# A change to a kernel

A Trainium2 kernel in raw Bass. Each change is traced through the code before it is run; then its result is given, and at the end why.

## The inputs

From the reference program:

~~~python
D_MODEL = 1024
BATCH = 1
SEQ = 256
DEPTH = 1
RWKV_WIDTH = D_MODEL // 2
RWKV_HEAD = 64
RWKV_HEADS = RWKV_WIDTH // RWKV_HEAD
DECAY_RANK = 64
AAA_RANK = 64
GATE_RANK = 128
RWKV_SPLITS = (RWKV_WIDTH, 2 * RWKV_WIDTH, 3 * RWKV_WIDTH,
               3 * RWKV_WIDTH + DECAY_RANK, 3 * RWKV_WIDTH + DECAY_RANK + AAA_RANK)
N_RWKV_COLS = 3 * RWKV_WIDTH + DECAY_RANK + AAA_RANK + GATE_RANK
LNX_EPS = 64e-5
S5_WIDTH = D_MODEL // 2
S5_GROUP = 16
S5_GROUPS = S5_WIDTH // S5_GROUP
S5_STATE = 64
STEP_MIN = 1e-3
STEP_MAX = 1e-1
N_IN_COLS = N_RWKV_COLS + S5_WIDTH + 2 * D_MODEL
D_FF = 256 * ((8 * D_MODEL // 3 + 255) // 256)
CONV_WIDTH = 3
NORM_EPS = 1e-6
DEPTH_2 = 2
CTX_LEN = 256
GRID_W = 64
GLA_HEADS = 4
GLA_KEY = D_MODEL // 2
GLA_VAL = D_MODEL
GLA_DK = GLA_KEY // GLA_HEADS
GLA_DV = GLA_VAL // GLA_HEADS
GLA_GATE_RANK = 16
GLA_TAU = 16.0
GLA_CHUNK = 64
MLA_HEADS = D_MODEL // 128
MLA_Q_RANK = 3 * D_MODEL // 8
MLA_KV_RANK = D_MODEL // 4
MLA_NOPE = 128
def setup_inputs(seed=0):
    out = dict(first_inputs(seed))
    for name, value in second_inputs(seed + 1).items():
        if name != "x":
            out[name + "_2"] = value
    return out
def setup_inputs(seed=0):
    import zlib
    import numpy as np
    out = dict(_drawn_inputs(seed))
    spreads = {}
    factors = {'b_gate': 8.0,
     'rwkv_w2': 8.0,
     'rwkv_lnx_b': 4.528,
     's5_a_re': 8.0,
     's5_b_glu': 8.0,
     'ffn_conv_b': 3.477,
     'ctx_2': 8.0,
     'c_ctx_2': 8.0,
     'b_ada_2': 6.305,
     'b_in_2': 8.0,
     'gla_wa_f_2': 8.0,
     'gla_ba_f_2': 44.443,
     'gla_wa_b_2': 8.0,
     'gla_ba_b_2': 33.67,
     'gla_norm_g_2': 8.0,
     'mla_q_norm_2': 8.0,
     'mla_kv_norm_2': 8.0,
     'mla_wuq_2': 8.0,
     'mla_wukv_2': 6.327,
     'mla_wo_2': 6.447,
     'conv_dw_2': 2.856,
     'conv_db_2': 8.0,
     'conv_ln_g_2': 35.404,
     'conv_ln_b_2': 64.0,
     'ffn_db_2': 8.0}
    for name, (base, spread) in spreads.items():
        noise = np.random.default_rng([zlib.crc32(name.encode()), seed]).standard_normal(out[name].shape)
        drawn = base * np.exp(spread * noise) if base else spread * noise
        out[name] = __import__('jax').numpy.asarray(drawn.astype(out[name].dtype))
    for name, factor in factors.items():
        out[name] = (out[name] * factor).astype(out[name].dtype)
    return out
~~~

## The kernel

This version passes the check below. Parts that the changes do not touch are left out, as marked.

~~~python
from contextlib import ExitStack
import numpy as np
import concourse.bass as bass
from concourse import mybir
P = 128
F32 = mybir.dt.float32
U32 = mybir.dt.uint32
ALU = mybir.AluOpType
ACT = mybir.ActivationFunctionType
AX_X = mybir.AxisListType.X
D = 1024
DT = D // P
TX = 256
# ... lines 14 to 25 left out
FT = FF1 // P
LAYERS = 2
# ... lines 28 to 34 left out
IN0 = dict(q=0, k=512, v=1024, r=2048, f=3072, b=3088, cq=3104, ckv=3488, kr=3744, ca=3808, cg=4832, gate=5856)
# ... lines 36 to 45 left out
RING = 6
WARM = 12
SLAB = 8
# ... lines 49 to 51 left out
def swapped(n):
    out = []
    for c in range(64):
        axis, half, f = c // 32, (c // 16) % 2, c % 16
# ... lines 56 to 67 left out
def shape_tables():
# ... lines 69 to 99 left out
    part = np.zeros((P, P))
    part[[64 * e + s for e in range(2) for s in swapped(64)], np.arange(P)] = 1
    return one, np.concatenate(mats + masks + [rope, twice.astype(np.float32), part.astype(np.float32)], 1)
ONE_NAMES = ["ident", "blk64", "low16 up16", "lowoff id64", "up64 upd64", "strips"]
# ... lines 104 to 149 left out
class Ffn:
    def __init__(self, tag, l, up, down, n, src, ready, z, zz, u, turns, down_turns, wsum, part):
        self.tag, self.l, self.up, self.down, self.hn, self.src, self.ready = tag, l, up, down, n // 2, src, ready
        self.z, self.zz, self.u, self.turns, self.down_turns, self.wsum, self.part = z, zz, u, turns, down_turns, wsum, part
    def key(self, m):
        return (self.tag, "up", m)
    def down_key(self, q):
        return (self.tag, "dn", q // len(DOWN), q % len(DOWN))
    def cols(self, c):
# ... lines 159 to 170 left out
        self.hn, self.wsum, self.part, self.seq = hn, wsum, part, seq
    def before(self, key, back=1):
# ... lines 173 to 176 left out
        self.sem, self.table, self.n = sem, table, 0
    def step(self, name=None):
        self.n += 1
        if name is not None:
            self.table[name] = (self.sem, self.n)
        return 1
def build(nc, t_in, out, known):
    table, stream, slab_last, job_of, slab_at = {}, [], {}, {}, {}
    ctx = ExitStack()
    with ctx:
        total = 53200
        sb = ctx.enter_context(nc.sbuf_tensor("sb", [P, total], F32))
        ps = ctx.enter_context(nc.psum_tensor("ps", [P, BANKS, 512], F32))
        sem = lambda n: ctx.enter_context(nc.semaphore(n))
        vector_steps, scalar_steps, pool_steps = sem("vector_steps"), sem("scalar_steps"), sem("pool_steps")
        tensor_jobs = sem("tensor_jobs")
        slab_loaded = [sem(f"slab_loaded{i}") for i in range(RING)]
        loaded = {n: sem("loaded_" + n) for n in ("x0", "x1", "par", "one", "rows1", "s5", "two0", "two1", "rowsl0", "rowsl1", "cond", "ctx")}
# ... lines 195 to 213 left out
        C = {n: one[:, i, :] for i, n in enumerate(ONE_NAMES)}
# ... lines 215 to 217 left out
        mod = alloc(LAYERS, 48, 2)
        X = alloc(DT, 512)
        eps_col = alloc(4)
        q_bias = alloc(LAYERS, 4)
        coef = alloc(LAYERS * 2, 2 * DT, 2)
        cond = alloc(DT, CONDW)
        base_top = top[0]
        def pc(key, i=0, n=1):
# ... lines 226 to 229 left out
        T, A, V, G = (Steps(x, table) for x in "TAVG")
        def step_of(step):
            if not known:
                return tensor_jobs, 1
            return names[known[step][0]], known[step][1]
        def at(step):
            return step_of(step)[1]
# ... lines 237 to 305 left out
        ffn1 = Ffn("f1", 0, "ffn_w_up", "ffn_w_down", TX, h, ("V", ("n3", "n", DT - 1)),
# ... lines 307 to 310 left out
        H = alloc(DT, 512)
# ... lines 312 to 328 left out
        S = alloc(2, GH, GDV)
# ... lines 330 to 339 left out
        Y = sb[:, b2_mark + 4864:b2_mark + 8960].rearrange("p (a b) -> p a b", b=512)
# ... lines 341 to 367 left out
        lnS = alloc(512)
        lnq = alloc(2, 512)
        gtc = alloc(DT, 512)
# ... lines 371 to 412 left out
        def open_job(key, hold=False):
            while jobs[0] % BANKS in held:
                jobs[0] += 1
            b = jobs[0] % BANKS
            jobs[0] += 1
            if hold:
                held.add(b)
            if b in bank_job:
                pe.wait_ge(*step_of(("free", bank_job[b])))
            bank_job[b] = key
            job_of[key] = b
            return ps[:, b, :]
        open_slabs = []
        def close_job(key):
            for s in open_slabs:
                slab_last[s] = ("job", key)
            open_slabs.clear()
            return T.step(("job", key))
# ... lines 431 to 435 left out
        def tile(name, l, r0, c):
            i = len(stream)
            stream.append((name, l, r0, c))
            s = i // SLAB
            if i % SLAB == 0:
                pe.wait_ge(slab_loaded[s % RING], 16 * (s // RING + 1))
            if i % SLAB == SLAB - 1:
                open_slabs.append(s)
            return ring[:, s % RING, i % SLAB, :]
        def tile4(name, l, r0, c):
# ... lines 446 to 450 left out
            first = tile(name, l, r0, c)
# ... lines 452 to 475 left out
        def v_block_sums(key, buf, free):
# ... lines 477 to 481 left out
            half = lambda s, q: ring[:, s % RING, 4 * q:4 * q + 4, :]
# ... lines 483 to 494 left out
            part_product(b, a11, src(0, 0), True).then_inc(tensor_jobs, T.step(("job", (key, "P1"))))
# ... lines 496 to 501 left out
            part_product(c, sums[0], turn(0), True).then_inc(tensor_jobs, T.step(("job", (key, "P5"))))
            pe.wait_ge(vector_steps, at(("S2", key)))
            pe.wait_ge(scalar_steps, at(("P1", key)))
            part_product(b, sums[1], turn(1), False).then_inc(tensor_jobs, T.step(("job", (key, "P6"))))
            a = open_job((key, "a"))[:, 0:hn]
            part_product(a, a12, src(1, 0), True).then_inc(tensor_jobs, T.step(("job", (key, "a"))))
            pe.wait_ge(vector_steps, at(("S3", key)))
            pe.wait_ge(scalar_steps, at(("P6", key)))
            part_product(b, a21, turn(2), False).then_inc(tensor_jobs, T.step(("job", (key, "P7"))))
            pe.wait_ge(vector_steps, at(("S4", key)))
            pe.wait_ge(scalar_steps, at(("P5", key)))
            part_product(c, sums[2], src(1, 1), False).then_inc(tensor_jobs, T.step(("job", (key, "c"))))
# ... lines 514 to 531 left out
            act.wait_ge(tensor_jobs, at(("job", (key, name))))
# ... lines 533 to 537 left out
            act.wait_ge(tensor_jobs, at(("job", (key, "b"))))
# ... lines 539 to 546 left out
            ve.wait_ge(tensor_jobs, at(("job", (key, "a"))))
# ... lines 548 to 551 left out
            ve.wait_ge(tensor_jobs, at(("job", (key, "c"))))
# ... lines 553 to 562 left out
        def t_pair(g, key, s, name, l, c1, c2, ready=None, first=False, product=part_product):
# ... lines 564 to 570 left out
            product(b, a11, src(0, 0), True).then_inc(tensor_jobs, T.step(("job", (key, "P1"))))
# ... lines 572 to 577 left out
            product(c, sums[0], turn(0), True).then_inc(tensor_jobs, T.step(("job", (key, "P5"))))
            pe.wait_ge(vector_steps, at(("S2", key)))
            pe.wait_ge(scalar_steps, at(("P1", key)))
            product(b, sums[1], turn(1), False).then_inc(tensor_jobs, T.step(("job", (key, "P6"))))
            a = open_job((key, "a"))[:, 0:hn]
            product(a, a12, src(1, 0), True).then_inc(tensor_jobs, T.step(("job", (key, "a"))))
            pe.wait_ge(vector_steps, at(("S3", key)))
            pe.wait_ge(scalar_steps, at(("P6", key)))
            product(b, a21, turn(2), False).then_inc(tensor_jobs, T.step(("job", (key, "P7"))))
            pe.wait_ge(vector_steps, at(("S4", key)))
            pe.wait_ge(scalar_steps, at(("P5", key)))
            product(c, sums[2], src(1, 1), False).then_inc(tensor_jobs, T.step(("job", (key, "c"))))
# ... lines 590 to 606 left out
        def a_pair_part(g, key, i, scale=1.0, bias=None):
            name, bk, read = UP_PARTS[i]
            old = g.before(key)
            act.wait_ge(tensor_jobs, at(("job", (key, name))))
# ... lines 611 to 619 left out
        def v_pair_parts(g, key, dst, scale=1.0, view=lambda x: x, then=None):
# ... lines 621 to 626 left out
                    ve.wait_ge(tensor_jobs, at(("job", (key, job))))
# ... lines 628 to 661 left out
                        ins.then_inc(tensor_jobs, T.step(("job", (f.tag, "dn", p, bk))))
# ... lines 663 to 677 left out
        def v_down_parts(f, p, dst, store=None, first_done=None):
            if p == 0:
                down_sums(f, 1)
            for q in (3 * p + 2, 3 * p + 3):
                if q < 12:
                    down_sums(f, q)
            got = {n_: ((f.tag, "dn", p, bk), x) for n_, bk, x in DOWN_BANKS}
            def ps_of(n_):
                key, x = got[n_]
                ve.wait_ge(tensor_jobs, at(("job", key)))
                return bank(key)[:, x * f.hn:(x + 1) * f.hn]
            def done(bk):
                table[("free", (f.tag, "dn", p, bk))] = ("V", V.n)
            def add(to, a, b):
                ve.wait_ge(vector_steps, V.n)
                ve.tensor_tensor(to, a, b, ALU.add).then_inc(vector_steps, V.step())
            def block(m, c, a, b, bk):
                add(dst(2 * p + m, c), a, b)
                table[(f.tag, "C", 2 * p + m, c)] = ("V", V.n)
                done(bk)
                if store is not None:
                    store(2 * p + m, c)
            p1, u = f.part[:, 0, :], f.part[:, 1, :]
            src = ps_of("P1")
            ve.wait_ge(vector_steps, V.n)
            ve.tensor_copy(p1, src).then_inc(vector_steps, V.step())
            block(0, 0, p1, ps_of("P2"), "A")
            add(u, p1, ps_of("P6"))
            add(p1, u, ps_of("P5"))
            block(0, 1, p1, ps_of("P3"), "C")
            if first_done is not None:
                first_done()
            add(u, u, ps_of("P7"))
            done("D")
            block(1, 1, u, ps_of("P5"), "B")
            block(1, 0, u, ps_of("P4"), "E")
            if p < 3:
                down_sums(f, 3 * p + 4)
        def project(key, name, l, ms, kt, rhs, n, ready=None):
            o = open_job(key)
            for i, c in enumerate(ms):
                for k in range(kt):
                    if ready is not None and i == 0:
                        pe.wait_ge(*step_of(ready(k)))
                    w = tile(name, l, k * P, c)
# ... lines 723 to 728 stand in the diff
                pe.wait_ge(*step_of(ready(k)))
                for j, (key, ms) in enumerate(jobs_):
                    for i, c in enumerate(ms):
                        w = tile(name, l, k * P, c)
                        ins = pe.matmul(o[j][:, i * n:(i + 1) * n], w, rhs(k), start=(k == 0 and i == 0), stop=(k == kt - 1), skip_group_check=True)
                        slab_done(ins, k == kt - 1)
                    if k == kt - 1:
                        ins.then_inc(tensor_jobs, T.step(("job", key)) if j < len(jobs_) - 1 else close_job(key))
        def bank(key):
            return ps[:, job_of[key], :]
        def ones_sum(key, src, kt, n, stat="ones"):
# ... lines 740 to 743 left out
        def a_norm(tag, src, ready=None):
            for k in range(DT):
                if ready is not None:
                    act.wait_ge(*step_of(ready(k)))
                act.activation(tmp8[:, k, :], src[:, k, :], ACT.Square).then_inc(scalar_steps, A.step((tag, "sq", k)))
            a_rstd(tag)
        def both_tables():
            act.add_instruction(mybir.InstLoadActFuncSet(name=nc.get_next_instruction_name(), engine=mybir.EngineType.Activation, act_func_set_id=LN_EXP_SET))
        def a_rstd(tag):
            both_tables()
            act.wait_ge(tensor_jobs, at(("job", (tag, "ms"))))
# ... lines 755 to 767 left out
        def v_norm(tag, src, dst, gain, resid=None):
# ... lines 769 to 778 left out
            ve.tensor_tensor(resid[:, k, :], resid[:, k, :], dst[:, k, :], ALU.add).then_inc(vector_steps, V.step((tag, "res", k)))
        def t_proj1(which, js):
            for j in js:
                c = (NRW if which == "u" else 0) + 2 * j * P
                project((which, j), "w_in", 0, [c, c + P], DT, lambda k: h[:, k, :], TX,
                        ready=(lambda k: ("n1", "n", k)) if (which, j) == ("u", 0) else None)
# ... lines 785 to 790 left out
                act.wait_ge(tensor_jobs, at(("job", (which, j))))
                act.copy(dst, bank((which, j)).rearrange("p (a b) -> p a b", b=TX)).then_inc(scalar_steps, A.step(("free", (which, j))))
        def a_gate1(j):
            act.wait_ge(tensor_jobs, at(("job", ("g", j))))
# ... lines 795 to 811 left out
                    act.wait_ge(tensor_jobs, at(("job", (n, j))))
# ... lines 813 to 816 left out
                act.wait_ge(tensor_jobs, at(("job", ("zg", j))))
# ... lines 818 to 829 left out
            act.wait_ge(tensor_jobs, at(("job", ("ss", 1))))
# ... lines 831 to 881 left out
                ve.wait_ge(tensor_jobs, at(("job", ("ss", j))))
# ... lines 883 to 911 left out
                ve.wait_ge(tensor_jobs, at(("job", ("bo", j))))
# ... lines 913 to 932 left out
                    act.wait_ge(tensor_jobs, at(("job", ("tr", n, tt))))
# ... lines 934 to 937 left out
        CHAIN = [("N2", "NdT", "Nd", "A"), ("N2T", "Nd", "NdT", "A"), ("Y", "N2", "Y", "V+"), ("N4", "N2T", "N2", "A"),
# ... lines 939 to 960 left out
                    ve.wait_ge(tensor_jobs, at(("job", ("gr", n, e))))
# ... lines 962 to 992 left out
        def a_chain(s, e):
            res, lh, rh, who = CHAIN[s]
            act.wait_ge(tensor_jobs, at(("job", ("ch", s, e))))
            act.copy(flat(mats(e, res)), bank(("ch", s, e))).then_inc(scalar_steps, A.step(("free", ("ch", s, e))))
            table[("m", s, e)] = table[("free", ("ch", s, e))]
        def v_chain(s, e):
            res, lh, rh, who = CHAIN[s]
            ve.wait_ge(tensor_jobs, at(("job", ("ch", s, e))))
# ... lines 1001 to 1003 left out
                ve.tensor_tensor(flat(mats(e, res)), flat(mats(e, res)), o, ALU.add).then_inc(vector_steps, V.step(("free", ("ch", s, e))))
# ... lines 1005 to 1038 left out
                act.wait_ge(tensor_jobs, at(("job", ("w", e))))
# ... lines 1040 to 1043 left out
                act.wait_ge(tensor_jobs, at(("job", ("tat", q))))
# ... lines 1045 to 1049 left out
                act.wait_ge(tensor_jobs, at(("job", ("u0", e))))
# ... lines 1051 to 1056 left out
        def t_serial():
            pe.wait_ge(scalar_steps, at(("free", ("u0", 1))))
            for c in range(4):
# ... lines 1060 to 1080 left out
                if c:
                    for m in range(RT):
                        pe.matmul(o[:, m * 64:(m + 1) * 64], ST[:, c, m, :], r4["Rt"][:, m, c * 64:(c + 1) * 64], start=(m == 0), stop=False,
                                  skip_group_check=True)
                for m in range(RT):
                    u = 4 * tt + m
                    for e, out_ in enumerate(HALVES):
                        y_ = o[out_, m * 64:(m + 1) * 64]
                        pe.matmul(y_, tm["v"][rows, tt, hcols(2 * m + e)], mats(e, "rk")[rows, u, :], start=(c == 0 and m == 0), stop=False,
                                  skip_group_check=True)
                    for e, out_ in enumerate(HALVES):
                        y_ = o[out_, m * 64:(m + 1) * 64]
                        ins = pe.matmul(y_, solved(c)[:, hcols(2 * m + e)], mats(e, "rb")[rows, u, :], start=False, stop=True,
                                        skip_group_check=True)
# ... lines 1095 to 1103 left out
                    ve.wait_ge(tensor_jobs, at(("job", ("us", c))))
# ... lines 1105 to 1107 left out
                    ve.wait_ge(tensor_jobs, at(("job", ("su", c))))
# ... lines 1109 to 1119 left out
                act.wait_ge(tensor_jobs, at(("job", ("y", c))))
# ... lines 1121 to 1125 left out
                act.wait_ge(tensor_jobs, at(("job", ("yv", j))))
# ... lines 1127 to 1143 left out
                ve.wait_ge(tensor_jobs, at(("job", ("ym", j))))
# ... lines 1145 to 1282 left out
                act.wait_ge(tensor_jobs, at(("job", ("bt", g))))
# ... lines 1284 to 1289 left out
            ve.wait_ge(tensor_jobs, at(("job", ("bu", s))))
# ... lines 1291 to 1293 left out
            ve.tensor_tensor(fwd2, bu, sin, ALU.mult).then_inc(vector_steps, V.step(("free", ("bu", s))))
# ... lines 1295 to 1303 left out
                ve.wait_ge(tensor_jobs, at(("job", ("ys", s // 4 - 1))))
# ... lines 1305 to 1318 left out
            ve.wait_ge(tensor_jobs, at(("job", ("ys", m))))
# ... lines 1320 to 1332 left out
                act.wait_ge(tensor_jobs, at(("job", ("gl", j))))
# ... lines 1334 to 1342 left out
        def t_merge1():
# ... lines 1344 to 1348 left out
            for j in range(4):
                project(("wo", j), "w_out", 0, [2 * j * P, (2 * j + 1) * P], DT, lambda k: mixin[:, k, :], TX,
                        ready=(lambda k: ("mi", k // 2)) if j == 0 else None)
# ... lines 1352 to 1364 left out
                ve.wait_ge(tensor_jobs, at(("job", ("bs", j))))
# ... lines 1366 to 1370 left out
                ve.wait_ge(tensor_jobs, at(("job", ("br", j))))
# ... lines 1372 to 1376 left out
            act.wait_ge(tensor_jobs, at(("job", (job, j))))
# ... lines 1378 to 1385 left out
        def t_ffn1():
            for m in range(FT):
                if m:
                    t_up_blocks(ffn1, m)
                else:
                    project(("up", m), "ffn_w_up", 0, [m * P, (FT + m) * P], DT, lambda k: h[:, k, :], TX,
                            ready=lambda k: ("n3", "n", k))
# ... lines 1393 to 1403 left out
        def a_ffn1():
            act.wait_ge(tensor_jobs, at(("job", ("up", 0))))
# ... lines 1406 to 1410 left out
            for m in range(1, FT):
                a_up_part(ffn1, m, 0)
                if m >= 2:
                    a_center1(m - 1)
                for i in range(1, 4):
                    a_up_part(ffn1, m, i)
                a_gelu1(m - 1)
                a_up_close(ffn1, m)
                if m == ADA_OUT:
                    a_ada(0)
            a_center1(FT - 1)
# ... lines 1422 to 1427 stand in the diff
            a_rstd("n4")
        def a_center1(m):
            e = m % 2
            if m >= 2:
                act.wait_ge(vector_steps, at(("cv", m - 2)))
            if m:
                act.wait_ge(vector_steps, at(("C12", ffn1.key(m))))
                act.wait_ge(scalar_steps, at(("free", (ffn1.key(m), "b"))))
            for g in range(2):
                act.activation(zb[e][:, g, :], zf[e][:, g, 2:TX + 2], ACT.Identity, bias=pc("conv_b", g * FT + m),
# ... lines 1438 to 1477 left out
        def t_ada(l, j):
# ... lines 1479 to 1482 left out
            for k in range(DT):
                w = tile4("w_ada_2", l, k * P, j * 512)
                q = 32 * (k % 4)
                ins = pe.matmul(o[q:q + 32, :], cond[:, k, c0:c0 + 32], w, start=(j == 0 and k < 4), stop=(j == ADA - 1 and k >= 4),
                                skip_group_check=True)
# ... lines 1488 to 1504 left out
        def v_ada_tr(l):
            ve.wait_ge(tensor_jobs, at(("job", ("adt", l))))
            for i in range(4):
                m_ = mod[:, l].rearrange("p (j i) c -> p j i c", i=4)[:, :, i, :]
                b = pc(("b_ada", l), 0, 48).rearrange("p (j i) -> p j i", i=4)[:, :, i:i + 1].to_broadcast([P, ADA, 2])
                ve.tensor_tensor(m_, bank(("adt", l))[:, 2 * ADA * i:2 * ADA * (i + 1)].rearrange("p (j c) -> p j c", c=2), b,
                                 ALU.add).then_inc(vector_steps, V.step(("free", ("adt", l))))
            ve.wait_ge(vector_steps, V.n)
# ... lines 1513 to 1518 stand in the diff
                act.wait_ge(*step_of(ready(k)))
                for c in range(n // TX):
                    act.activation(H[:, k, c * TX:(c + 1) * TX], X[:, k, c * TX:(c + 1) * TX], ACT.Identity,
                                   bias=mod[:, l, 3 * part * DT + k, c:c + 1],
                                   scale=mod[:, l, (3 * part + 1) * DT + k, c:c + 1]).then_inc(scalar_steps, A.step(("H", l, part, k)))
# ... lines 1524 to 1530 stand in the diff
            for m in range(0, 4, 2):
                if n == 512:
                    t_pair(g, ("qp", l, m), s, "w_in_2", l, IN0["q"] + m * P, IN0["q"] + (m + 1) * P)
                else:
                    for e in range(2):
                        project(("q", l, m + e), "w_in_2", l, [IN0["q"] + (m + e) * P], DT, hr(n), n)
                if m == 0:
                    t_gate2(l, "c")
            for j in range(4):
                t_pair(g, ("vp", l, j), s, "w_in_2", l, IN0["v"] + 2 * j * P, IN0["v"] + (2 * j + 1) * P, product=turned_product)
        def token_pairs(a):
            return a.rearrange("p (a b) -> p a b", b=P)
        def a_gla_in(l, n):
            g = in_pairs[l]
            for m in range(2):
# ... lines 1546 to 1548 left out
                act.activation(kT[:, m, :], bank(("k", l, m)), ACT.Identity, bias=pc(("b_in", l, "k"), m)).then_inc(scalar_steps, A.step(("free", ("k", l, m))))
# ... lines 1550 to 1553 left out
            act.activation(kT[:, 3, 0:TX], bank((key, "b"))[:, 0:TX], ACT.Identity, bias=b[1]).then_inc(scalar_steps, A.step(("free", (key, "b"))))
# ... lines 1555 to 1576 left out
        def v_gla_in(l, n):
# ... lines 1578 to 1602 left out
            for j in range(4):
# ... lines 1604 to 1608 left out
                cols = slice(2 * j * P, (2 * j + 2) * P)
# ... lines 1610 to 1638 left out
        def a_gate2_steps(l, ph, parts):
            w = 2048 // parts
            def step(i):
                cols = gate_tmp(ph)[:, i * w:(i + 1) * w]
                if i == 0:
                    both_tables()
                act.wait_ge(scalar_steps, A.n)
                act.activation(cols, cols, ACT.Exp, scale=-1.0).then_inc(scalar_steps, A.step())
                act.wait_ge(scalar_steps, A.n)
                act.activation(cols, cols, ACT.Ln, bias=eps_col[:, 2:3]).then_inc(scalar_steps, A.step(("lsg", l, ph)))
# ... lines 1649 to 1905 left out
        def v_gla_S(l, u, ph, i, d, tt):
            if needs(l, ph, i)[1]:
# ... lines 1908 to 1914 left out
                nxt = ("c", 1) if (ph, i) == ("c", 0) else (("x", 0) if (ph, i) == ("c", 1) else ("x", 1))
# ... lines 1916 to 1988 left out
        def a_branch_0(l, n):
# ... lines 1990 to 1996 left out
            for key in g.seq:
                kind, _, m = key
# ... lines 1999 to 2016 left out
        def v_branch_0(l, n):
            g, hn = out_pairs[l], n // 2
            for i, key in enumerate(g.seq):
# ... lines 2020 to 2022 left out
                kind, _, m = key
# ... lines 2024 to 2050 left out
        def v_branch_c(l, n):
# ... lines 2052 to 2057 left out
            for i, m in enumerate((2, 4, 6)):
                pair_sums(g, i + 1)
                key = ("cp", l, m)
                def gated(e, c):
                    cols = slice(c * hn, (c + 1) * hn)
# ... lines 2063 to 2462 left out
        def t_branch_c(l, n):
# ... lines 2464 to 2471 left out
            for m in range(2):
                project(("br2", l, 2, m), "conv_wo_2", l, [m * P], DT, lambda k: acc(k)[:, 0:n], n,
                        ready=(lambda k: ("csilu", l, k)) if m == 0 else None)
# ... lines 2475 to 2514 left out
        def v_ln_sqsum(tag, n, k):
            ve.wait_ge(scalar_steps, at((tag, "sq", k)))
            ve.wait_ge(vector_steps, V.n)
            ve.tensor_tensor(lnS[:, 0:n], lnS[:, 0:n], lnq[:, k % 2, 0:n], ALU.add).then_inc(vector_steps, V.step((tag, "sqread", k)))
            table[(tag, "sqsum")] = table[(tag, "sqread", k)]
        def a_ln_rs(tag, n):
            both_tables()
            act.wait_ge(tensor_jobs, at(("job", (tag, "var"))))
            act.activation(lnS[:, 0:n], bank((tag, "var"))[:, 0:n], ACT.Ln, bias=eps_col[:, 0:1], scale=1.0 / D).then_inc(scalar_steps, A.step(("free", (tag, "var"))))
            act.wait_ge(scalar_steps, A.n)
            act.activation(lnS[:, 0:n], lnS[:, 0:n], ACT.Exp, scale=-0.5).then_inc(scalar_steps, A.step((tag, "rs")))
        def v_ln(tag, buf, n):
            ve.wait_ge(vector_steps, V.n)
            ve.wait_ge(tensor_jobs, at(("job", (tag, "mean"))))
            for k in range(DT):
                ve.scalar_tensor_tensor(out=buf(k)[:, 0:n], in0=bank((tag, "mean"))[:, 0:n], scalar=-1.0 / D, in1=buf(k)[:, 0:n],
                                                op0=ALU.mult, op1=ALU.add).then_inc(vector_steps, V.step((tag, "cen", k)))
                if k >= 3:
                    v_ln_sqsum(tag, n, k - 2)
            table[("free", (tag, "mean"))] = table[(tag, "cen", DT - 1)]
            for k in (DT - 2, DT - 1):
                v_ln_sqsum(tag, n, k)
            ve.wait_ge(scalar_steps, at((tag, "rs")))
            for k in range(DT):
                ve.tensor_tensor(buf(k)[:, 0:n], buf(k)[:, 0:n], lnS[:, 0:n], ALU.mult).then_inc(vector_steps, V.step((tag, "nrm", k)))
            ve.wait_ge(vector_steps, V.n)
        def t_ln_pivot(tag, n):
# ... lines 2542 to 2548 stand in the diff
            pe.wait_ge(vector_steps, at((tag, "sqsum")))
            ov = open_job((tag, "var"))
            pe.matmul(ov[:, 0:n], C["ones"], lnq[:, 0, 0:n], start=True, stop=False, skip_group_check=True)
            if fill is not None:
                fill()
            pe.wait_ge(vector_steps, at((tag, "cen", DT - 1)))
            pe.matmul(o[:, 0:n], C["ones"], X[:, DT - 1, 0:n], start=False, stop=True, skip_group_check=True).then_inc(
                tensor_jobs, T.step(("job", (tag, "delta"))))
            pe.wait_ge(scalar_steps, at((tag, "sq", DT - 1)))
            pe.matmul(ov[:, 0:n], C["ones"], gtc[:, DT - 1, 0:n], start=False, stop=True, skip_group_check=True).then_inc(
                tensor_jobs, close_job((tag, "var")))
        def a_ln_squares(tag, n, ks):
            for k in ks:
# ... lines 2562 to 2567 stand in the diff
            act.activation(lnq[:, 1, 0:n], bank((tag, "delta"))[:, 0:n], ACT.Square, scale=1.0 / D).then_inc(scalar_steps, A.step((tag, "delta2")))
            act.wait_ge(vector_steps, at((tag, "var")))
            act.activation(lnS[:, 0:n], lnq[:, 1, 0:n], ACT.Ln, bias=eps_col[:, 0:1]).then_inc(scalar_steps, A.step())
            act.wait_ge(scalar_steps, A.n)
            act.activation(lnS[:, 0:n], lnS[:, 0:n], ACT.Exp, scale=-0.5).then_inc(scalar_steps, A.step((tag, "rs")))
            if nxt is None:
                return
            a = coef[:, 2 * nxt[0] + nxt[1]]
            for k in range(DT):
                act.wait_ge(vector_steps, at((tag, "nrm", k)))
                for c in range(n // TX):
                    cols = slice(c * TX, (c + 1) * TX)
                    act.activation(H[:, k, cols], X[:, k, cols], ACT.Identity, bias=a[:, DT + k, c:c + 1],
                                   scale=a[:, k, c:c + 1]).then_inc(scalar_steps, A.step(("H", *nxt, k)))
        def v_coef(l, part, gain, beta):
# ... lines 2583 to 2585 left out
            ve.tensor_tensor(a[:, 0:DT, :], up, by(gain), ALU.mult).then_inc(vector_steps, V.step())
            ve.tensor_tensor(a[:, DT:2 * DT, :], up, by(beta), ALU.mult).then_inc(vector_steps, V.step())
            ve.wait_ge(vector_steps, V.n)
            ve.tensor_tensor(a[:, DT:2 * DT, :], a[:, DT:2 * DT, :], mod[:, l, 3 * part * DT:(3 * part + 1) * DT, :], ALU.add).then_inc(vector_steps, V.step(("coef", l, part)))
        def part_of(gate):
            return gate // 3
        def v_ln_close(l, n, jobname, gate, tag, gain, beta, nxt):
            paired = jobname == "wo2"
# ... lines 2594 to 2601 left out
            def out_pair(m, first_done=None):
                key = ("wp", l, m)
                col = lambda c: c if n == 512 else 0
                def resid(e, c):
                    ve.wait_ge(vector_steps, V.n)
                    x = X[:, m + e, c * hn:(c + 1) * hn]
                    ve.scalar_tensor_tensor(out=x, in0=gct[:, e, c * hn:(c + 1) * hn], scalar=mod[:, l, gate * DT + m + e, col(c):col(c) + 1],
                                            in1=x, op0=ALU.mult, op1=ALU.add).then_inc(vector_steps, V.step())
                v_pair_parts(g, key, lambda e, c: gct[:, e, c * hn:(c + 1) * hn], then=resid)
                if first_done is not None:
                    first_done()
                ve.wait_ge(tensor_jobs, at(("job", (key, "b"))))
                x = X[:, m + 1, 0:hn]
                ve.scalar_tensor_tensor(out=x, in0=bank((key, "b"))[:, 0:hn], scalar=mod[:, l, gate * DT + m + 1, 0:1],
                                        in1=x, op0=ALU.mult, op1=ALU.add).then_inc(vector_steps, V.step(("free", (key, "b"))))
# ... lines 2617 to 2624 left out
            def centred(k):
                table[(tag, "cen", k)] = ("V", V.n)
            def off_mean(k):
                ve.scalar_tensor_tensor(out=X[:, k, 0:n], in0=bank((tag, "delta"))[:, 0:n], scalar=-1.0 / D, in1=X[:, k, 0:n],
                                                op0=ALU.mult, op1=ALU.add).then_inc(vector_steps, V.step((tag, "off", k)))
# ... lines 2630 to 2632 left out
            def block_resid(m, c):
                ve.wait_ge(vector_steps, V.n)
                w = n // TX
                gain_ = mod[:, l, gate * DT + m, c if w == 2 else 0:(c if w == 2 else 0) + 1]
                x = X[:, m, f.cols(c)]
                ve.scalar_tensor_tensor(out=x, in0=f.part[:, 2, :], scalar=gain_, in1=x, op0=ALU.mult, op1=ALU.add).then_inc(vector_steps, V.step())
            for m in range(DT - 2):
# ... lines 2640 to 2643 left out
                elif not blocked:
                    v_resid(l, n, jobname, gate, m)
                elif m % 2 == 0:
                    v_down_parts(f, m // 2, lambda m, c: f.part[:, 2, :], block_resid)
                if m < PIVOT:
                    v_ln_sum(tag, Xk, n, m)
            ve.wait_ge(tensor_jobs, at(("job", (tag, "pivot"))))
            ve.wait_ge(vector_steps, V.n)
            for k in range(DT):
# ... lines 2653 to 2667 stand in the diff
                centred(DT - 1)
                sum_squares((DT - 2,))
            elif paired:
                sum_squares(range(1, DT - 2))
                out_pair(DT - 2, first_done=close_sixth)
                centred(DT - 1)
                sum_squares((DT - 2,))
            else:
# ... lines 2676 to 2680 left out
            ve.wait_ge(tensor_jobs, at(("job", (tag, "delta"))))
            ve.wait_ge(scalar_steps, at((tag, "delta2")))
            off_mean(0)
            ve.wait_ge(tensor_jobs, at(("job", (tag, "var"))))
            ve.scalar_tensor_tensor(out=lnq[:, 1, 0:n], in0=bank((tag, "var"))[:, 0:n], scalar=1.0 / D, in1=lnq[:, 1, 0:n],
                                            op0=ALU.mult, op1=ALU.subtract).then_inc(vector_steps, V.step((tag, "var")))
# ... lines 2687 to 2689 left out
            ve.wait_ge(scalar_steps, at((tag, "rs")))
            for k in range(DT):
                ve.wait_ge(vector_steps, at((tag, "off", k)))
                ve.tensor_tensor(X[:, k, 0:n], X[:, k, 0:n], lnS[:, 0:n], ALU.mult).then_inc(vector_steps, V.step((tag, "nrm", k)))
# ... lines 2694 to 2697 left out
            for k in range(DT - 1 if nxt is None else 0, DT):
                if nxt is not None:
                    ve.wait_ge(scalar_steps, at(("H", *nxt, k)))
                v_affine(tag, Xk, n, gain, beta, k)
            ve.wait_ge(vector_steps, V.n)
        def v_affine(tag, buf, n, gain, beta, k):
            ve.wait_ge(vector_steps, at((tag, "nrm", k)))
            ve.tensor_scalar(buf(k)[:, 0:n], buf(k)[:, 0:n], pc(gain, k), pc(beta, k), ALU.mult, ALU.add).then_inc(vector_steps, V.step((tag, "out", k)))
        def Xk(k):
            return X[:, k, :]
        def t_wout(l, n):
            for m in range(2):
                project(("wo2", l, m), "w_out_2", l, [m * P], DT, lambda k: Y[:, k, 0:n], n,
                        ready=(lambda k: ("Y", l, 2, k)) if m == 0 else None)
# ... lines 2712 to 2715 left out
        def v_resid(l, n, jobname, gate, m):
            ve.wait_ge(tensor_jobs, at(("job", (jobname, l, m))))
            for c in range(n // TX):
                ve.scalar_tensor_tensor(out=X[:, m, c * TX:(c + 1) * TX], in0=bank((jobname, l, m))[:, c * TX:(c + 1) * TX],
                                                scalar=mod[:, l, gate * DT + m, c:c + 1], in1=X[:, m, c * TX:(c + 1) * TX],
                                                op0=ALU.mult, op1=ALU.add).then_inc(vector_steps, V.step(("free", (jobname, l, m)) if c == n // TX - 1 else None))
        def t_ffn2(l, n):
            H_ready = lambda k: ("H", l, 1, k)
            blocked = "l%d" % l in BLOCKED
# ... lines 2725 to 2730 stand in the diff
                elif n == TX:
                    project(("fu", l, m), "ffn_wup_2", l, [m * P, (FT + m) * P], DT, hr(n), n)
                else:
                    for g in range(2):
                        project(("fu", l, m, g), "ffn_wup_2", l, [(g * FT + m) * P], DT, hr(n), n)
                if l == 0 and m == ADA_OUT_2 + 1:
                    t_ada_tr(1)
            if blocked:
# ... lines 2739 to 2743 left out
            for m in range(DT):
                project(("fd", l, m), "ffn_wdown_2", l, [m * P], FT, lambda k: u2[:, k, 0:n], n,
                        ready=(lambda k: ("u2", l, k)) if m == 0 else None)
# ... lines 2747 to 2849 left out
        def _(tensor):
# ... lines 2851 to 2905 left out
        def _(scalar):
# ... lines 2907 to 2910 left out
            act.wait_ge(loaded["par"], at("loaded_par"))
# ... lines 2912 to 2923 left out
                if CHAIN[s][3] == "A":
                    for e in range(2):
                        a_chain(s, e)
            a_apply()
            a_y()
            a_merge1()
            a_norm("n3", xT, ready=lambda k: ("n2", "res", k))
            a_ffn1()
# ... lines 2932 to 2939 stand in the diff
                a_branch_0(l, n)
                a_mla(l, n)
                a_branch(l, n, 1, gtm, first=2)
                a_branch_c(l, n)
                for m in (2, 4, 6):
                    for i in range(4):
                        a_pair_part(mix_pairs[l], ("wp", l, m), i)
                        if m == 6 and i in (1, 2):
                            a_ln_squares(("l1", l), n, range(3 * i - 3, 3 * i))
# ... lines 2949 to 2952 left out
        def _(vector):
            nonlocal ve
            ve = vector
            ve.memset(C["ones"], 1.0).then_inc(vector_steps, V.step("ones"))
            ve.memset(eps_col[:, 0:1], EPS).then_inc(vector_steps, V.step())
            ve.memset(eps_col[:, 1:2], LNX_EPS).then_inc(vector_steps, V.step())
            ve.memset(eps_col[:, 2:3], 1.0).then_inc(vector_steps, V.step("consts"))
            ve.memset(pj[:, :, 0:1], 0.0).then_inc(vector_steps, V.step("zero_pj"))
            ve.wait_ge(loaded["par"], at("loaded_par"))
            ve.wait_ge(loaded["x0"], at("loaded_x0"))
            ve.wait_ge(loaded["x1"], at("loaded_x1"))
# ... lines 2964 to 3010 left out
        def _(gpsimd):
# ... lines 3012 to 3032 left out
        def _(sp):
# ... lines 3034 to 3115 left out
def kernel(**inputs):
# ... lines 3117 to 3119 left out
    _, stream, table = make(new, {}, 1024)
    nc, stream, _ = make(new, table, len(stream) // SLAB)
# ... lines 3122 to 3125 left out
~~~

## The check

Each version is built for the chip and then run in the instruction-level simulator with its race detector on. The run must end, and the outputs must be finite and agree with the reference within bounds. A version can fail by a data race, a semaphore race, a deadlock, NaN or inf, wrong values, a read of memory that it has not written, or a refusal by the build. The simulator fills memory that was never written with NaN and refuses most reads of bytes that still belong to an earlier tile.

## Change 1, to the kernel above

~~~diff
--- before.py
+++ after.py
@@ -723,6 +723,17 @@
                     ins = pe.matmul(o[:, i * n:(i + 1) * n], w, rhs(k), start=(k == 0), stop=(k == kt - 1))
                     slab_done(ins, i == len(ms) - 1 and k == kt - 1)
             ins.then_inc(tensor_jobs, close_job(key))
+        def project_halves(jobs_, name, l, ready):
+            o = [open_job(key) for key, _ in jobs_]
+            w = [[tile(name, l, k * P, c) for _, c in jobs_] for k in range(DT)]
+            for c in (1, 0):
+                cols = slice(c * TX, (c + 1) * TX)
+                for k in range(DT):
+                    pe.wait_ge(*step_of(ready(k, c)))
+                    for j, (key, _) in enumerate(jobs_):
+                        ins = pe.matmul(o[j][:, cols], w[k][j], H[:, k, cols], start=(k == 0), stop=(k == DT - 1), skip_group_check=True)
+                        if k == DT - 1 and c == 0:
+                            ins.then_inc(tensor_jobs, T.step(("job", key)) if j < len(jobs_) - 1 else close_job(key))
         def project_across(jobs_, name, l, kt, rhs, n, ready):
             o = [open_job(key) for key, _ in jobs_]
             for k in range(kt):
@@ -1422,6 +1433,9 @@
             a_gelu1(FT - 1)
             act.wait_ge(tensor_jobs, at(("job", ("n3", "ms"))))
             for m in range(DT):
+                if m == DT - 2:
+                    act.wait_ge(tensor_jobs, at(("job", (ffn1.key(FT - 1), "b"))))
+                    a_mod_half(1, range(4))
                 for c in range(2):
                     act.wait_ge(vector_steps, at(("f1", "C", m, c)))
                 act.activation(tmp8[:, m, :], mixed[:, m, :], ACT.Square).then_inc(scalar_steps, A.step(("n4", "sq", m)))
@@ -1513,6 +1527,14 @@
             for part in range(2):
                 a0 = (3 * part + 1) * DT
                 ve.tensor_scalar(mod[:, l, a0:a0 + DT, :], mod[:, l, a0:a0 + DT, :], 1.0, None, ALU.add).then_inc(vector_steps, V.step(("mod", l)))
+        def a_mod_half(c, ks):
+            act.wait_ge(vector_steps, at(("mod", 0)))
+            act.wait_ge(loaded["ctx"], at("loaded_ctx"))
+            cols = slice(c * TX, (c + 1) * TX)
+            for k in ks:
+                act.activation(H[:, k, cols], X[:, k, cols], ACT.Identity, bias=mod[:, 0, k, c:c + 1],
+                               scale=mod[:, 0, DT + k, c:c + 1]).then_inc(scalar_steps, A.step(("Hc", 0, 0, k, c)))
+                table[("H", 0, 0, k)] = table[("Hc", 0, 0, k, c)]
         def a_mod(l, part, n, ready):
             act.wait_ge(vector_steps, at(("mod", l)))
             for k in range(DT):
@@ -1524,7 +1546,10 @@
         def hr(n):
             return lambda k: H[:, k, 0:n]
         def t_gla_in(l, n):
-            project_across([(("k", l, m), [IN0["k"] + m * P]) for m in range(2)], "w_in_2", l, DT, hr(512), 512, lambda k: ("H", l, 0, k))
+            if True:
+                project_halves([(("k", l, m), IN0["k"] + m * P) for m in range(2)], "w_in_2", l, lambda k, c: ("Hc", l, 0, k, c))
+            else:
+                project_across([(("k", l, m), [IN0["k"] + m * P]) for m in range(2)], "w_in_2", l, DT, hr(512), 512, lambda k: ("H", l, 0, k))
             g, s = in_pairs[l], in_src[l]
             t_pair(g, ("kp", l, 2), s, "w_in_2", l, IN0["k"] + 2 * P, IN0["k"] + 3 * P, first=True)
             project(("lr", l), "w_in_2", l, ["lr"], DT, hr(512), 512)
@@ -2542,7 +2567,59 @@
             pe.wait_ge(vector_steps, at((tag, "sum")))
             o = open_job((tag, "pivot"))
             pe.matmul(o[:, 0:n], C["ones"], lnS[:, 0:n], start=True, stop=True).then_inc(tensor_jobs, close_job((tag, "pivot")))
+        def t_ln_close_halves(tag, fill):
+            for c in (1, 0):
+                cols = slice(c * TX, (c + 1) * TX)
+                o = open_job((tag, "delta", c))
+                pe.wait_ge(vector_steps, at((tag, "rest", c)))
+                pe.matmul(o[:, cols], C["ones"], lnS[:, cols], start=True, stop=False, skip_group_check=True)
+                pe.matmul(o[:, cols], C["ones"], X[:, DT - 1, cols], start=False, stop=True, skip_group_check=True).then_inc(
+                    tensor_jobs, close_job((tag, "delta", c)))
+                o = open_job((tag, "var", c))
+                pe.wait_ge(vector_steps, at((tag, "sqsum", c)))
+                pe.wait_ge(scalar_steps, at((tag, "sq", DT - 1, c)))
+                pe.matmul(o[:, cols], C["ones"], lnq[:, 0, cols], start=True, stop=False, skip_group_check=True)
+                pe.matmul(o[:, cols], C["ones"], gtc[:, DT - 1, cols], start=False, stop=True, skip_group_check=True).then_inc(
+                    tensor_jobs, close_job((tag, "var", c)))
+                if c and fill is not None:
+                    fill()
+        def a_ln_close_halves(tag, nxt, ks):
+            a_ln_squares(tag, 512, [k for k in ks if k < DT - 2])
+            half = lambda c: slice(c * TX, (c + 1) * TX)
+            a = coef[:, 2 * nxt[0] + nxt[1]]
+            def square(k, c):
+                act.wait_ge(vector_steps, at((tag, "cen", k, c)))
+                act.activation(gtc[:, k, half(c)], X[:, k, half(c)], ACT.Square).then_inc(scalar_steps, A.step((tag, "sq", k, c)))
+            def delta2(c):
+                act.wait_ge(tensor_jobs, at(("job", (tag, "delta", c))))
+                act.activation(lnq[:, 1, half(c)], bank((tag, "delta", c))[:, half(c)], ACT.Square, scale=1.0 / D).then_inc(scalar_steps, A.step((tag, "delta2", c)))
+            def root(c):
+                act.wait_ge(vector_steps, at((tag, "var", c)))
+                act.activation(lnS[:, half(c)], lnq[:, 1, half(c)], ACT.Ln, bias=eps_col[:, 0:1]).then_inc(scalar_steps, A.step())
+                act.wait_ge(scalar_steps, A.n)
+                act.activation(lnS[:, half(c)], lnS[:, half(c)], ACT.Exp, scale=-0.5).then_inc(scalar_steps, A.step((tag, "rs", c)))
+            def modulate(k, c):
+                act.wait_ge(vector_steps, at((tag, "nrm", k, c)))
+                act.activation(H[:, k, half(c)], X[:, k, half(c)], ACT.Identity, bias=a[:, DT + k, c:c + 1],
+                               scale=a[:, k, c:c + 1]).then_inc(scalar_steps, A.step(("Hc", *nxt, k, c)))
+                table[("H", *nxt, k)] = table[("Hc", *nxt, k, c)]
+            square(DT - 2, 1)
+            square(DT - 2, 0)
+            square(DT - 1, 1)
+            both_tables()
+            delta2(1)
+            square(DT - 1, 0)
+            root(1)
+            delta2(0)
+            for k in range(DT):
+                modulate(k, 1)
+                if k == 3:
+                    root(0)
+            for k in range(DT):
+                modulate(k, 0)
         def t_ln_close(tag, n, fill=None):
+            if n == 512:
+                return t_ln_close_halves(tag, fill)
             pe.wait_ge(vector_steps, at((tag, "rest")))
             o = open_job((tag, "delta"))
             pe.matmul(o[:, 0:n], C["ones"], lnS[:, 0:n], start=True, stop=False, skip_group_check=True)
@@ -2562,6 +2639,8 @@
                 act.wait_ge(vector_steps, at((tag, "cen", k)))
                 act.activation(gtc[:, k, 0:n], X[:, k, 0:n], ACT.Square).then_inc(scalar_steps, A.step((tag, "sq", k)))
         def a_ln_close(tag, n, nxt, ks=range(DT)):
+            if n == 512:
+                return a_ln_close_halves(tag, nxt, ks)
             a_ln_squares(tag, n, ks)
             both_tables()
             act.wait_ge(tensor_jobs, at(("job", (tag, "delta"))))
@@ -2653,15 +2732,76 @@
                 off_pivot(k)
             ve.wait_ge(vector_steps, V.n)
             ve.tensor_tensor(lnS[:, 0:n], X[:, 4, 0:n], X[:, 5, 0:n], ALU.add).then_inc(vector_steps, V.step())
-            def close_sixth():
-                centred(DT - 2)
-                ve.wait_ge(vector_steps, V.n)
-                ve.tensor_tensor(lnS[:, 0:n], lnS[:, 0:n], X[:, DT - 2, 0:n], ALU.add).then_inc(vector_steps, V.step((tag, "rest")))
             def sum_squares(ks):
                 for k in ks:
                     ve.wait_ge(scalar_steps, at((tag, "sq", k)))
                     ve.wait_ge(vector_steps, V.n)
                     ve.tensor_tensor(lnq[:, 0, 0:n], gtc[:, 0, 0:n] if k == 1 else lnq[:, 0, 0:n], gtc[:, k, 0:n], ALU.add).then_inc(vector_steps, V.step((tag, "sqsum")))
+            half = lambda c: slice(c * TX, (c + 1) * TX)
+            def rest_half(c):
+                ve.wait_ge(vector_steps, V.n)
+                table[(tag, "cen", DT - 1, c)] = ("V", V.n)
+                ve.tensor_tensor(lnS[:, half(c)], lnS[:, half(c)], X[:, DT - 2, half(c)], ALU.add).then_inc(vector_steps, V.step((tag, "rest", c)))
+                ve.wait_ge(scalar_steps, at((tag, "sq", DT - 2, c)))
+                ve.tensor_tensor(lnq[:, 0, half(c)], lnq[:, 0, half(c)], gtc[:, DT - 2, half(c)], ALU.add).then_inc(vector_steps, V.step((tag, "sqsum", c)))
+            def sixth_halves():
+                for c in range(2):
+                    table[(tag, "cen", DT - 2, c)] = ("V", V.n)
+            def resid_halves(m, c):
+                block_resid(m, c)
+                if (m, c) == (DT - 1, 1):
+                    rest_half(1)
+            def off_half(k, c):
+                ve.wait_ge(scalar_steps, at((tag, "delta2", c)))
+                ve.scalar_tensor_tensor(out=X[:, k, half(c)], in0=bank((tag, "delta", c))[:, half(c)], scalar=-1.0 / D, in1=X[:, k, half(c)],
+                                        op0=ALU.mult, op1=ALU.add).then_inc(vector_steps, V.step((tag, "off", k, c)))
+                table[("free", (tag, "delta", c))] = table[(tag, "off", k, c)]
+            def var_half(c):
+                ve.wait_ge(scalar_steps, at((tag, "delta2", c)))
+                ve.wait_ge(tensor_jobs, at(("job", (tag, "var", c))))
+                ve.scalar_tensor_tensor(out=lnq[:, 1, half(c)], in0=bank((tag, "var", c))[:, half(c)], scalar=1.0 / D, in1=lnq[:, 1, half(c)],
+                                        op0=ALU.mult, op1=ALU.subtract).then_inc(vector_steps, V.step((tag, "var", c)))
+                table[("free", (tag, "var", c))] = table[(tag, "var", c)]
+            def norm_half(c, beside=None):
+                for k in range(DT):
+                    ve.wait_ge(scalar_steps, at((tag, "rs", c)))
+                    ve.wait_ge(vector_steps, at((tag, "off", k, c)))
+                    ve.tensor_tensor(X[:, k, half(c)], X[:, k, half(c)], lnS[:, half(c)], ALU.mult).then_inc(vector_steps, V.step((tag, "nrm", k, c)))
+                    if k + 3 < DT:
+                        off_half(k + 3, c)
+                    if k == 1 and beside is not None:
+                        beside()
+                table[(tag, "nrm", DT - 1)] = table[(tag, "nrm", DT - 1, c)]
+            if n == 512:
+                sum_squares(range(1, DT - 2))
+                if paired:
+                    def first():
+                        sixth_halves()
+                        rest_half(1)
+                    out_pair(DT - 2, first_done=first)
+                else:
+                    v_down_parts(f, DT // 2 - 1, lambda m, c: f.part[:, 2, :], resid_halves, first_done=sixth_halves)
+                rest_half(0)
+                ve.wait_ge(tensor_jobs, at(("job", (tag, "delta", 1))))
+                off_half(0, 1)
+                var_half(1)
+                off_half(1, 1)
+                off_half(2, 1)
+                norm_half(1, lambda: var_half(0))
+                ve.wait_ge(tensor_jobs, at(("job", (tag, "delta", 0))))
+                for k in range(3):
+                    off_half(k, 0)
+                norm_half(0)
+                for k in range(DT):
+                    ve.wait_ge(scalar_steps, at(("Hc", *nxt, k, 0)))
+                    table[(tag, "nrm", k)] = table[(tag, "nrm", k, 0)]
+                    v_affine(tag, Xk, n, gain, beta, k)
+                ve.wait_ge(vector_steps, V.n)
+                return
+            def close_sixth():
+                centred(DT - 2)
+                ve.wait_ge(vector_steps, V.n)
+                ve.tensor_tensor(lnS[:, 0:n], lnS[:, 0:n], X[:, DT - 2, 0:n], ALU.add).then_inc(vector_steps, V.step((tag, "rest")))
             if blocked:
                 sum_squares(range(1, DT - 2))
                 v_down_parts(f, DT // 2 - 1, lambda m, c: f.part[:, 2, :], block_resid, first_done=close_sixth)
@@ -2725,6 +2865,8 @@
             for m in range(FT):
                 if blocked and m:
                     t_up_blocks(ffn2[l], m)
+                elif m == 0 and n == 512:
+                    project_halves([(("fu", l, m, g), (g * FT + m) * P) for g in range(2)], "ffn_wup_2", l, lambda k, c: ("Hc", l, 1, k, c))
                 elif m == 0:
                     project_across([(("fu", l, m), [m * P, (FT + m) * P])] if n == TX else [(("fu", l, m, g), [(g * FT + m) * P]) for g in range(2)],
                                    "ffn_wup_2", l, DT, hr(n), n, H_ready)
@@ -2932,8 +3074,10 @@
             for l in range(LAYERS):
                 n = 512 if l == 0 else TX
                 if l == 0:
-                    act.wait_ge(loaded["ctx"], at("loaded_ctx"))
-                    a_mod(l, 0, 512, lambda k: ("n4", "res", k))
+                    a_mod_half(1, range(4, DT))
+                    for k in range(DT):
+                        act.wait_ge(vector_steps, at(("n4", "res", k)))
+                        a_mod_half(0, (k,))
                 a_gla_in(l, n)
                 a_gla(l)
                 a_gla_out(l, n)
~~~

### Trace

1. The diff, hunk by hunk.
- `project_halves`: opens one bank per job, takes all weight tiles first, then runs column half 1, then half 0; waits on `ready(k, c)`.
- `a_ffn1`: at `m == DT - 2`, waits on job `(ffn1.key(FT - 1), "b")`, then writes `H[:, 0:4, 256:512]`.
- `a_mod_half`: reads `X`, `mod[:, 0]`; names `("Hc", 0, 0, k, c)`.
- `t_gla_in`: `if True:` sends every layer through `project_halves`, ready name `("Hc", l, 0, k, c)`.
- `t_ln_close_halves`, `a_ln_close_halves`: four banks (delta, var per half); `lnS`, `lnq`, `gtc`, `X`, `H` by halves; taken when `n == 512`.
- `v_ln_close`: half helpers and an `n == 512` branch.
- `t_ffn2`: `m == 0 and n == 512` uses `project_halves` with `("Hc", l, 1, k, c)`.
- Scalar main: `a_mod` for layer 0 replaced by `a_mod_half` calls.

2. Names. `n = 512 if l == 0 else TX`, so the halves paths run for both closes of layer 0. `("Hc", 0, 0, k, 1)` is set for k 0..3 in `a_ffn1` and k 4..7 in the main loop; half 0 follows for all k. `("Hc", 0, 1, ..)` and `("Hc", 1, 0, ..)` come from `modulate` with `nxt` = (0,1) and (1,0); `coef[:, 2 * nxt[0] + nxt[1]]` fits that pairing. Is a name missing for layer 1's `t_gla_in`? It reads `("Hc", 1, 0, k, c)`, written by the 512-wide close of layer 0. The alias `("H", *nxt, k)` ends on half 0, the later step. No lookup is left open in the printed lines.

3. PSUM flags in `project_halves`. Half 1 accumulates k 0..7 into columns 256..511; `start=(k == 0)` of half 0 then clears the bank's bits. The Trainium skill, PSUM — Partial Sum Buffer, states that this clears bits and leaves data, and that matmuls complete in program order. Half 1 is finished by then and is only read afterwards. Readers wait on the job step at `k == DT - 1 and c == 0`. The values survive.

4. Ring. `DT * 2` = 16 tiles, the same (k, j) order as `project_across`, span 2 or 3 slabs of 8 against `RING = 6`. Slabs finished inside stay in `open_slabs` until `close_job` on the last matmul. `slab_done` is no longer called; its body is left out. A slab closed by the previous job is at least 6 slabs back from any awaited load, so the early `tile` waits are met.

5. Early write of `H` in `a_ffn1`. `H = alloc(DT, 512)` follows the `ffn1` buffers; whether it overlays them is in lines left out. The reads are ordered by `("mod", 0)` and `loaded["ctx"]`. Does `("mod", 0)` come in time? `a_ada(0)` sits inside the `m` loop, before this point; the position of `v_ada_tr(0)` on the vector queue is left out.

6. Blocked close. `v_down_parts` order: block(0,0), block(0,1), `first_done`, block(1,1), block(1,0). `sixth_halves` names the step after both halves of tile 6 are stored. `resid_halves(7, 1)` calls `rest_half(1)` after `X[:, 7, 256:512]` is updated; `("cen", 7, 1)` is that step. `rest_half(0)` follows block(1,0). Each centre name covers its write.

7. Paired close (`jobname == "wo2"`, l = 0, m = 6). `out_pair` runs `v_pair_parts(..., then=resid)`, then `first_done`, then a final update of `X[:, m + 1, 0:hn]` with `hn` = 256. That final update supplies block (1,0), so the three others, (1,1) among them, come from `resid` before `first`. The old `close_sixth` relied on tile 6 there. `rest_half(1)` names `("cen", 7, 1)` after `ve.wait_ge(vector_steps, V.n)`; `rest_half(0)` comes after the final update. The order holds.

8. Can `rest_half(1)` deadlock against the last pair's `b` job? It waits for scalar `("sq", 6, 1)`. The scalar does all four `a_pair_part` calls for m = 6 first, with `a_ln_squares` for k 0..5 between them, and then `a_ln_close`. `a_pair_part` waits on tensor jobs; `square(6, 1)` waits on `("cen", 6, 1)`, a step before `rest_half`. The tensor's delta job waits on `("rest", 1)`, issued before the scalar wait. A cycle needs part 3 to wait on a vector step after `first`; its printed waits show none, and the rest is left out.

9. Same-engine order in `rest_half`. The `lnq[:, 0]` add reads the result of `sum_squares`, covered by the opening `V.n` wait. The two adds touch different buffers. `rest_half(0)` and `rest_half(1)` use disjoint columns.

10. Bank sharing between engines. `delta2(c)` reads bank delta c on scalar; `off_half` waits on `("delta2", c)` before its read. `var_half` alone reads bank var c, after its job. Delta and var of each half are separate `open_job` banks. The free names end on `off_half(7, c)` and `var_half(c)`.

11. `X` write after read. `off_half(k, 1)` overwrites `X[:, k, 256:512]`. Readers: the delta matmul of `X[:, 7]` (job delta 1, waited), and `square(6,1)`, `square(7,1)`, `a_ln_squares`. For k = 0 the write comes before `var_half(1)`, and its only scalar wait is `delta2(1)`, which follows those squares on the scalar queue and carries a higher count of `scalar_steps`; the scalar queue is strict FIFO. For half 0, `delta2(0)` follows `square(7, 0)`. These are covered by count.

12. `lnS`, `lnq[:, 1]`. `root(c)` overwrites `lnS` half c after `("var", c)`, which follows `delta2(c)`, which follows job delta c, the tensor reader. `root(c)` reads `lnq[:, 1]` after `var_half(c)`. `norm_half` waits on `("rs", c)`.

13. Cycle test by hand. Vector: off(0,1), var(1), off(1,1), off(2,1), nrm(0,1), nrm(1,1), var(0), …, nrm(7,1). Scalar: delta2(1), sq(7,0), root(1), delta2(0), modulate 0..3, root(0). `var_half(0)` needs delta2(0), issued before any modulate, and job var 0, which needs `sqsum 0` and `sq(7,0)`, both earlier. Between the halves the tensor runs `fill()`; its body and waits are left out. Four banks plus fill are below the rotation unless fill opens many; a wrap onto delta 1 would wait for off(7,1), which comes after `var_half(0)` at k = 1 and so after job var 0. That cycle needs fill to open enough jobs for the bank rotation to wrap before var 0 opens, which is not shown.

14. `v_affine` overwrites all 512 columns of `X[:, k]` after `("Hc", *nxt, k, 0)`, later than half 1's modulate, and after `("nrm", k, 0)`. `modulate` rewrites `H` only after every pair job of the closing projection, via the nrm chain.

15. Weighing. No fault is certain on the printed lines. Open risks, in order: a bank-rotation cycle through `fill()`; an overlay of `H` on live `ffn1` buffers; the dropped `slab_done`. The riskiest access is the early `H[:, 0:4, 256:512]` write, closed by `act.wait_ge(tensor_jobs, at(("job", (ffn1.key(FT - 1), "b"))))` together with the waits on `("f1", "C", m, c)` for m 0..5. The forecast is a pass.

Verdict before the run: it passes the check (chance of passing: 60 in 100).

### Result

The version passed the check. It also gave the right result on a Trainium2 chip.

## Why change 1 passed

A near version failed with a data race:

~~~text
PsumBankConflict: PSUM bank conflict (core 0): Activation READ(ps) and the earlier DVE READ(ps) both use PSUM bank 2, partitions 0-31, and nothing orders them: the earlier instruction is DVE instruction #1918 and engine Activation is only synchronized with DVE instructions through #1913.
[cut]
~~~

From that version to this one:

~~~diff
--- before.py
+++ after.py
@@ -2753,4 +2753,5 @@
                     rest_half(1)
             def off_half(k, c):
+                ve.wait_ge(scalar_steps, at((tag, "delta2", c)))
                 ve.scalar_tensor_tensor(out=X[:, k, half(c)], in0=bank((tag, "delta", c))[:, half(c)], scalar=-1.0 / D, in1=X[:, k, half(c)],
                                         op0=ALU.mult, op1=ALU.add).then_inc(vector_steps, V.step((tag, "off", k, c)))
~~~

The tightest place is the per-half delta bank, which two engines read. ScalarE reads it in `delta2(c)`, the `ACT.Square` of `bank((tag, "delta", c))`; VectorE reads it in `off_half(k, c)`. A wait on the tensor job orders each reader after the matmul, not after the other reader. The line that keeps it right is `ve.wait_ge(scalar_steps, at((tag, "delta2", c)))` at the head of `off_half`.

The near version lacked that line. There `off_half(0, 1)` had only the wait on `("job", (tag, "delta", 1))` in front of it; the `delta2` wait in `var_half(1)` came one instruction later. Half 0 stayed covered, because `var_half(0)` runs inside `norm_half(1, ...)` before `off_half(0, 0)`. The message reports an Activation read and DVE read #1918 on bank 2, partitions 0-31, with nothing ordering them; the pair is likely `delta2(1)` and `off_half(0, 1)`.

The rule comes from the Trainium skill, PSUM — Partial Sum Buffer: two engines on one bank and quadrant collide, read against read included, and readers can get wrong data. The message agrees with it. The near version on a chip: not run. The full-width path was protected by `ve.wait_ge(scalar_steps, at((tag, "delta2")))` before `off_mean(0)`.

The trace in hindsight. The forecast was right. Step 10 decided it: "`off_half` waits on `("delta2", c)` before its read" is the line whose absence failed the near version. Step 15 ranked the early `H` write as riskiest instead of this bank.

Step 11 is right in "delta2(1), which follows those squares": `square(DT - 1, 1)` and `square(DT - 2, 1)` do precede it on the scalar queue. Step 4 is false in "A slab closed by the previous job is at least 6 slabs back from any awaited load": the previous job can close the slab directly before; the slab that is 6 back is the one whose slot, `s % RING`, an awaited load reuses.

Steps 4, 5, 7, 8 and 13 rested on left-out lines: `slab_done`, the overlay of `H`, `v_pair_parts`, `a_pair_part`, `fill()`. The pass settles all three open doubts for this build: no cycle through `fill()`, no reported overlay race, no fault from the dropped `slab_done`.

To carry over. When a stage is split into halves and its helpers are reordered, check every PSUM bank and quadrant that both ScalarE and VectorE read: the first read by the second engine must be ordered after the first engine's read, for example by a wait on the first engine's step, since a shared wait on the matmul job does not order the two readers.
